# A change to a kernel

A Trainium2 kernel in raw Bass. Each change is traced through the code before it is run; then its result is given, and at the end why.

## The inputs

From the reference program:

~~~python
D_MODEL = 1024
BATCH = 1
SEQ = 256
DEPTH = 2
N_MIXERS = 2
N_EVEN = (DEPTH + 1) // 2
N_ODD = DEPTH // 2
ALPHA = (2.0 * DEPTH) ** 0.25
BETA_INIT = (8.0 * DEPTH) ** -0.25
LN_EPS = 1e-5
GDN_K_HEADS = 4
GDN_V_HEADS = 8
GDN_HEAD_K = 128
GDN_HEAD_V = 128
GDN_KDIM = GDN_K_HEADS * GDN_HEAD_K
GDN_VDIM = GDN_V_HEADS * GDN_HEAD_V
GDN_CONV = 4
GDN_CHUNK = 64
GDN_QKV = 2 * GDN_KDIM + GDN_VDIM
GDN_IN = GDN_QKV + GDN_VDIM + 2 * GDN_V_HEADS
GDN_EPS = 1e-6
SWA_Q_HEADS = 16
SWA_KV_HEADS = 2
SWA_GROUP = SWA_Q_HEADS // SWA_KV_HEADS
SWA_HEAD_DIM = 64
SWA_WINDOW = 128
SWA_BLOCK = 128
SWA_QDIM = SWA_Q_HEADS * SWA_HEAD_DIM
SWA_KVDIM = SWA_KV_HEADS * SWA_HEAD_DIM
SWA_IN = SWA_QDIM + 2 * SWA_KVDIM
REL_BUCKETS = 32
REL_MAX_DIST = 128
FFN_DIM = 2816
N_EXPERTS = 8
TOP_K = 2
EXPERT_DIM = 3584
N_HEADS = 8
HEAD_DIM = 128
ATTN_WIDTH = N_HEADS * HEAD_DIM
IDX_HEADS = 16
IDX_DIM = 64
TOPK_MAX = 256
Q_BLOCK = 128
D_RNN = 1408
RNN_BLOCKS = 16
CONV_WIDTH = 4
LRU_C = 8.0
def setup_inputs(seed=0):
    out = dict(first_inputs(seed))
    for name, value in second_inputs(seed + 1).items():
        if name != "x":
            out[name + "_2"] = value
    return out
def setup_inputs(seed=0):
    import zlib
    import numpy as np
    out = dict(_drawn_inputs(seed))
    spreads = {}
    factors = {'a_norm_w': 4.74,
     'b_b_in': 3.161,
     'b_sinks': 3.87,
     'norm_g_2': 3.681,
     'conv_b_2': 3.017,
     'b_rg_2': 8.0,
     'b_ig_2': 8.0,
     'final_g_2': 2.776}
    for name, (base, spread) in spreads.items():
        noise = np.random.default_rng([zlib.crc32(name.encode()), seed]).standard_normal(out[name].shape)
        drawn = base * np.exp(spread * noise) if base else spread * noise
        out[name] = __import__('jax').numpy.asarray(drawn.astype(out[name].dtype))
    for name, factor in factors.items():
        out[name] = (out[name] * factor).astype(out[name].dtype)
    return out
~~~

## The kernel

This version passes the check below. Parts that the changes do not touch are left out, as marked.

~~~python
from contextlib import ExitStack
import concourse.bass as bass
from concourse import mybir
from concourse.alu_op_type import AluOpType as ALU
F32 = mybir.dt.float32
F32R = mybir.dt.float32r
I32 = mybir.dt.int32
U32 = mybir.dt.uint32
ACT = mybir.ActivationFunctionType
ALL = slice(None)
AX_X = mybir.AxisListType.X
T = 256
# ... lines 13 to 16 left out
NEG = -1.0e30
RAW = 6
PIECES = 5
MORE_PIECES = 9
WINDOW_PIECES = 7
FAST = 4 * 2048 + 512 + 2048 + 2048
# ... lines 23 to 29 stand in the diff
SHARED = {
    "pe_start": ("par", "band"),
    "pe_norms": ("g_sums", "sums"),
    "pe_turned": ("k_turned", "v_turned"),
    "pe_decay": ("kk", "kq", "g_rows"),
    "pe_inverse": ("inv_t", "inv_a", "inv", "w"),
    "pe_chunks": ("v_new", "kv", "out_sum"),
    "pe_attention": ("scores", "p_turned", "pv"),
    "pe_index": ("rot", "iw_turned", "dots"),
# ... lines 39 to 43 left out
    "act_gates": ("b_exp", "rk", "g_exp", "a_exp", "ln", "kds", "egc", "dl", "lam_exp", "sin", "cos", "top2_exp"),
    "act_conv": ("tap0", "silu", "squares"),
# ... lines 46 to 51 left out
    "act_index": ("iw", "ikw", "relu", "swap"),
    "act_columns": ("iq", "xr", "q", "k", "v", "ga_th", "gr_th", "ma", "mb"),
# ... lines 54 to 67 left out
    "dve_index": ("sin_sign", "rot_sin", "ik_cos", "roped", "weighed", "kept"),
# ... lines 69 to 71 left out
    "dve_columns": ("ga", "gr", "ya"),
# ... lines 73 to 85 left out
    def up(self, name, *key, by=1):
        family = FAMILY.get(name, name)
        n = self.count[family] = self.count.get(family, 0) + by
        self.value[name, key] = n
        return self.sem(name), by
    def at(self, name, *key):
        if self.dry:
            return self.sem(name), 1
        return self.sem(name), self.value[name, key] if key or name != "dve" else self.count[name]
class Dry:
# ... lines 96 to 99 left out
    def __gt__(self, other):
# ... lines 101 to 105 left out
class Lane:
    def __init__(self):
        self.back = []
    def tick(self, n=1):
        for _ in range(n):
# ... lines 111 to 113 left out
            try:
                next(g)
# ... lines 116 to 118 left out
    def step(self, nb, pace, also):
        if pace:
            self.tick(pace(nb))
        if also and nb % 2:
            next(also, None)
# ... lines 124 to 129 left out
class Weights:
# ... lines 131 to 148 left out
    def assign(self):
        slots = {i: None for i in range(self.first)}
        age = {i: -1 for i in slots}
        self.after = {None: []}
        live = self.first
        state = [0, None]
        bars = [x for kind, x in self.order if kind == "bar"] + [len(self.pieces)]
        def fill():
            while state[0] < bars[0]:
                x = self.pieces[state[0]]
# ... lines 159 to 163 left out
                self.after.setdefault(state[1], []).append(state[0])
                state[0] += 1
        fill()
        for n, (kind, x) in enumerate(self.order):
            if kind == "use":
                state[1] = last = x
# ... lines 170 to 173 left out
            elif kind == "bar":
                bars.pop(0)
                last, state[1] = state[1], "bar"
# ... lines 177 to 183 left out
        assert state[0] == len(self.pieces)
# ... lines 185 to 199 left out
def _program(nc, ctx, p, out):
    S = Signals(nc, ctx)
    up, at = S.up, S.at
# ... lines 203 to 207 left out
    with nc.sbuf_tensor("work", [128, WORK], F32) as work:
# ... lines 209 to 211 left out
    bank = [ctx.enter_context(nc.psum_tensor(f"bank{i}", [128, 512], F32)) for i in range(8)]
    def dram(name, shape):
        return nc.dram_tensor(name, shape, F32, kind="Internal").ap()
    class Stack:
        at = 0
    def take(n):
        a = Stack.at
# ... lines 219 to 225 stand in the diff
    vb, sk = take(128), take(16)
    LD = v3(take(256), 2)
    LT = take(24)
    eps = {"ln": LT[:, 16:17], "h": LT[:, 17:18]}
    base = Stack.at
    def C(k):
        return consts[:, k * 128:(k + 1) * 128]
    ident, ones = C(C_ID), C(C_ONE)
# ... lines 234 to 242 left out
    Stack.at = base
# ... lines 244 to 272 left out
    N1.S, N1.KR = heads(X[:, 0, :]), heads(X[:, 1, :])
# ... lines 274 to 286 left out
    def chunk_rows(c):
        return slice(64 * (c % 2), 64 * (c % 2) + 64)
# ... lines 289 to 294 left out
    Stack.at = base
# ... lines 296 to 302 left out
    Stack.at = base
# ... lines 304 to 316 left out
    Stack.at = base
    B2.cosA, B2.sinA, B2.cosI, B2.sinI = (take(T) for _ in range(4))
# ... lines 319 to 334 left out
    rt = take(256)
    B2.tmp = take(4 * T + 4 + 176 + 64)
    N4.lg, N4.sel, N4.gate, N4.rank, N4.rank2 = (v3(rt[:, 16 * i:16 * i + 16], 2) for i in range(5))
    N4.mx, N4.m1 = (v3(rt[:, 16 * i:16 * i + 16], 2) for i in (5, 6))
    N4.left = v4(rt[:, 192:224], 2, 2)
    N4.g01 = v3(rt[:, 128:132], 2)
    N4.oh = v4(rt[:, 144:176], 2, 2)
    N4.cnt = rt[:, 176:184]
    N4.cm = rt[:, 184:185]
# ... lines 344 to 347 left out
    Stack.at = B2.base
    L2.KT, L2.IQ = v3(take(8 * T), 8), v3(take(8 * T), 8)
    L2.rb = take(4096)
    L2.IK = take(T)
    L2.iwv = v3(LD[:, 0, 0:32], 2)
    L2.m8 = v3(take(16), 2)
    L2.st = take(64)
    Stack.at = max(Stack.at, WORK - FAST)
    at_fast = Stack.at - (WORK - FAST)
    L2.QT = v3(take(8 * T), 8)
    L2.VV = v3(take(2 * D), 2)
    pT = take(2 * 512)
    L2.GA = v3(take(8 * T), 8)
    L2.GR = v3(take(11 * T), 11)
    L2.A2 = tuple(v3(fast[:, at_fast + i:at_fast + i + 8 * T], 8) for i in (0, 5120))
    L2.R2 = tuple(v3(fast[:, at_fast + i:at_fast + i + 11 * T], 11) for i in (2048, 7168))
    L2.rl = v3(take(2 * 512), 2)
    sw = take(2 * 4 * 88)
    L2.XC, L2.AA, L2.TH, L2.XS = (v3(L2.rb[0:88, 1024 * i:1024 * i + 1024], 4) for i in range(4))
    L2.WR = sw[0:88, :].rearrange("p (a c d) -> p a c d", a=2, c=4)
    L2.pT = v3(pT, 2)
    L2.s0, L2.s1 = pT[:, 0:128], pT[:, 128:384]
    L2.rt = v3(take(2 * 512), 2)
    L2.ikw = L2.rl[0:80, 1, 0:T]
    L2.bufs = [L2.rl[:, 0, :], L2.rl[:, 1, :], L2.rt[:, 0, :], L2.rt[:, 1, :]]
    L2.MA, L2.MB = L2.IQ, L2.KT
    L2.keep = (B2.keep[:, 0:128], B2.keep[:, 128:384])
    L2.hv = v3(L2.rb[:, 0:11 * T], 11)
    class HN:
# ... lines 377 to 379 left out
        junk = L2.GA[:, 0:4, :].rearrange("p a b -> p (a b)")
# ... lines 381 to 387 left out
    def one(q):
# ... lines 389 to 530 left out
    def sync_program(sp):
# ... lines 532 to 539 left out
        sp.dma_start(ident, p["c_main"][:, 0:128]).then_inc(*up("const", by=16))
# ... lines 541 to 544 left out
        sp.dma_start(consts[:, 128:], p["c_main"][:, 128:]).then_inc(*up("const_more", by=16))
# ... lines 546 to 552 left out
        with sp.If(flag > 0):
# ... lines 554 to 556 left out
            sp.wait_ge(*at("cos", 1))
# ... lines 558 to 571 left out
    def pool_program(gp):
# ... lines 573 to 583 left out
        gp.dma_start(scr_band, em[0:16, :].unsqueeze(1).broadcast_to([16, 16, 384])).then_inc(*up("band_out", 0, by=16))
        def level(lv):
            for gi in range(4):
# ... lines 587 to 590 left out
                gp.tensor_tensor(N1.LEV[lv % 3][gi], N1.E[gi][:, 0], G_LEVEL(lv).unsqueeze(1).broadcast_to([128, 4, 64]), ALU.mult).then_inc(*up("level", lv, gi))
# ... lines 592 to 605 left out
        for gi in range(4):
            t, hg = gi // 2, gi % 2
            gp.wait_ge(*at("g_exps", gi))
            gp.wait_ge(*at("silu", 2))
# ... lines 610 to 618 left out
        for t in range(2):
# ... lines 620 to 622 left out
            gp.tensor_tensor(zz, zz, N1.nw.unsqueeze(1).broadcast_to([128, 8, 128]), ALU.mult).then_inc(*up("z_scaled", t))
# ... lines 624 to 647 left out
        gp.wait_ge(*at("cos", 1))
# ... lines 649 to 710 left out
    def tensor_program(pe):
        lane = Lane()
        tick = lane.tick
        busy = {}
        def claim(b):
            if b in busy:
                pe.wait_ge(*at(*busy[b]))
# ... lines 718 to 724 left out
        def fm(tiles, xt, banks, ev, ticks=0, pace=None, also=None, pairs=iter(())):
            n = len(tiles)
            for nb, i in enumerate(range(0, n, 2)):
                m = min(2, n - i)
                b = banks[nb % len(banks)]
                for j in range(m):
                    x = tiles[i + j]
                    _, w = piece_view(W, x)
                    pe.wait_ge(*at("lo", x))
                    if j == 0:
                        claim(b)
                    for k in range(8):
                        k_ = mm3(bank[b][:, j * T:(j + 1) * T], sl(w, ALL, k), sl(xt, ALL, k), k == 0, k == 7)
                    k_.then_inc(*up("used", x))
                    if j + 1 < m:
                        tick(ticks // 2)
                busy[b] = (*ev, i)
                next(pairs, None)
                tick(ticks - ticks // 2 if m == 2 else ticks)
                lane.step(nb, pace, also)
# ... lines 745 to 759 left out
        def rm(blocks, xt, banks, ev, ticks=0, c0=0, each=0, also=None):
# ... lines 761 to 849 left out
        busy[5] = ("par_rows",)
        def first_part():
            def each(o, l, r):
                for j in range(4):
                    for c in range(2):
                        rs = chunk_rows(c)
# ... lines 856 to 889 left out
            def v_turn(n):
                pe.wait_ge(*at("silu", 8 + 2 * n))
# ... lines 892 to 943 left out
            pe.wait_ge(*at("silu", 2))
# ... lines 945 to 947 left out
            for gi in range(4):
# ... lines 949 to 951 left out
                for j in range(4):
                    for c in range(2):
                        rs = chunk_rows(c)
# ... lines 955 to 969 left out
            for t in range(2):
                b = 3 + 3 * t
                for i in range(8):
                    if i % 4 == 0:
                        pe.wait_ge(*at("upd", 5, 2 * t + i // 4))
                    for c in range(2):
                        rs = chunk_rows(c)
# ... lines 977 to 1002 left out
        busy[4] = ("ba",)
# ... lines 1004 to 1006 left out
        busy[5] = ("band_em",)
# ... lines 1008 to 1029 left out
        def own(c, hg):
            t, rs = c // 2, slice(64 * (c % 2), 64 * (c % 2) + 64)
# ... lines 1032 to 1049 left out
        for c in range(4):
            t, rs = c // 2, slice(64 * (c % 2), 64 * (c % 2) + 64)
# ... lines 1052 to 1259 left out
        busy[4] = ("swa_k",)
        narrow(bank[5], T_sv, 128, 5)
        busy[5] = ("swa_v",)
# ... lines 1263 to 1311 left out
        busy[5] = ("logits",)
# ... lines 1313 to 1317 left out
        pe.matmul(bank[7][:, 8:16], C(C_LT), sel[:, 1, :], start=False, stop=True)
        pe.matmul(bank[7][:, 16:24], ones, sel[:, 0, :], start=True, stop=False)
        pe.matmul(bank[7][:, 16:24], ones, sel[:, 1, :], start=False, stop=True).then_inc(*up("counts"))
        busy[7] = ("ranked",)
        def experts(o, W_, gu, dn, side):
# ... lines 1323 to 1365 left out
            def down(n):
                e, g = STEPS[n]
                pe.wait_ge(*at(o + "lo_h", n))
                if n == NS - 1:
                    for h in range(2):
                        for j, x in enumerate(dn[n]):
# ... lines 1372 to 1374 left out
                            k = mm3(bank[4 + h][:, :], sl(N4.hT[n % 2], ALL, j), sl(w, ALL, 0, slice(512 * h, 512 * h + 512)), False, j == 3)
# ... lines 1376 to 1381 left out
                for j, x in enumerate(dn[n]):
                    _, w = piece_view(W_, x)
                    pe.wait_ge(*at(o + "lo", x))
                    for h in range(2):
                        if g == 0 and j == 0:
                            claim(4 + h)
                        k = mm3(bank[4 + h][:, :], sl(N4.hT[n % 2], ALL, j), sl(w, ALL, 0, slice(512 * h, 512 * h + 512)), g == 0 and j == 0, g == 6 and j == 3)
# ... lines 1389 to 1415 left out
            for n in range(NS + 3):
# ... lines 1417 to 1425 left out
                elif g == 2 and n > 2:
# ... lines 1427 to 1461 left out
        with pe.If(flag > 0):
# ... lines 1463 to 1465 left out
            pe.wait_ge(*at("cos", 1))
# ... lines 1467 to 1473 left out
        def h_cols(l, t):
            pe.wait_ge(*at("h_rows", l, t))
            pe.wait_ge(*at("h_diag", l, t))
            for g in range(2):
                b = h_bank(t, g)
                claim(b)
                for j in range(4):
                    cs = slice((4 * g + j) * 128, (4 * g + j + 1) * 128)
                    k = pe.matmul(bank[b][:, j * 128:(j + 1) * 128], HN.G[l][:, t, cs], LD[:, t, :], start=True, stop=True)
                k.then_inc(*up("cols", ("h", l), t, g))
                busy[b] = ("lo_x", ("h", l), t, g)
        for l in range(2):
            t_ = T_l[l]
# ... lines 1487 to 1504 stand in the diff
                busy[5] = ("ik_cos", l)
                claim(4)
                for t in range(2):
# ... lines 1508 to 1517 stand in the diff
                    wd = 128 * (n + 1)
                    nh = 512 // wd
                    for g in range(0, 16, 2 * nh):
                        claim(4)
                        claim(5)
                        for i in range(nh):
                            for par in range(2):
                                rs, h = slice(64 * par, 64 * par + 64), g + par + 2 * i
                                k = pe.matmul(bank[4 + par][:, i * wd:(i + 1) * wd], L2.IQ[rs, h // 2, n * 128:n * 128 + 128], L2.IK[rs, 0:wd], start=True, stop=True)
# ... lines 1527 to 1534 left out
            def qk2(u, q, o, l=l):
                hs, wd, n = u
                pe.wait_ge(*at("roped", l, "k", 6))
                return pe.matmul(o, L2.QT[:, hs[q], n * 128:n * 128 + 128], L2.KT[:, hs[q], 0:wd], start=True, stop=True)
# ... lines 1539 to 1565 left out
            rn, ix, at_ = rnn_steps(), index_steps(), attention_steps()
# ... lines 1567 to 1575 left out
            fm(t_["iq"], XT, (2, 3, 0, 1), ("iq", l))
            lane.back[:] = [ix]
            fm(t_["xr"], XT, (2, 3, 0, 1), ("xr", l), ticks=2)
            rm(t_["v1"], XT, (0, 1), ("v", l), c0=1, each=1, also=rn)
            fm(t_["q"], XT, (2, 3, 0, 1), ("q", l), ticks=2, also=rn)
            fm(t_["k"], XT, (2, 3, 0, 1), ("k", l), ticks=2, also=rn)
            fm(t_["ga"], XT, (0, 1, 2, 3), ("ga", l), ticks=2, also=rn)
            lane.finish(ix)
            lane.back[:] = [at_]
            fm(t_["gr"], XT, (0, 1), ("gr", l), ticks=2, also=rn)
            fm(t_["ma"], XT, (0, 1), ("ma", l), ticks=2, pairs=rn)
            lane.finish(at_)
            lane.back[:] = [rn]
            fm(t_["mb"], XT, (0, 1, 2, 3), ("mb", l), pace=lambda nb: 1)
            lane.finish(rn)
            pe.wait_ge(*at("ga_lo", l, 3))
            fm(t_["ya"], L2.A2, (0, 1, 2, 3), ("ya", l))
# ... lines 1593 to 1604 left out
    def swa_cols(t, j):
        n = 2 if t else 4
        return slice(n * j, n * j + n), slice(t * 128, (t + 1) * 128)
# ... lines 1608 to 1612 left out
    def scalar_program(a):
        lane = Lane()
        tick = lane.tick
        def hi(W_, o, x):
# ... lines 1617 to 1622 left out
            a.copy(dst[0], src).then_inc(*up(o + "hi", x))
        def after(x, W_=W, o=MAIN):
            for y in W_.after.get(x, ()):
                hi(W_, o, y)
        def fm(tiles, evac, ticks=0, pace=None, also=None, pairs=iter(())):
            n = len(tiles)
            for nb, i in enumerate(range(0, n, 2)):
                m = min(2, n - i)
                for j in range(m):
                    after(tiles[i + j])
                    if j + 1 < m:
                        tick(ticks // 2)
                evac(i, m, nb, tiles[i + m - 1])
                next(pairs, None)
                tick(ticks - ticks // 2 if m == 2 else ticks)
                lane.step(nb, pace, also)
# ... lines 1639 to 1643 left out
        def rm(blocks, evac, ticks=0, c0=0, each=0, also=None):
            for c, mine in enumerate(blocks, c0):
                for q, x in enumerate(mine):
                    after(x)
                    tick(each)
                    if also and q == 3:
                        next(also, None)
                for t in range(2):
                    evac(t, c, mine[-1])
                    tick(ticks)
# ... lines 1654 to 1658 left out
        def cols_hi(n, dst, t):
            for g in range(2):
                a.wait_ge(*at("cols", n, t, g))
                a.copy(dst[0][:, 4 * g:4 * g + 4, t * 128:(t + 1) * 128], v3(bank[6 + g][:, :], 4)).then_inc(*up("hi_x", n, t, g))
        def root_table(n):
            a.activation(LT[:, 18 + n:19 + n], eps["ln"], ACT.Sqrt)
        def residual_norm(n, junk, tail):
# ... lines 1666 to 1677 left out
            for t in TILES[n]:
                for g in range(2):
                    a.wait_ge(*at("cols", n, t, g))
                    a.copy(XT[0][:, 4 * g:4 * g + 4, t * 128:(t + 1) * 128], v3(bank[6 + g - 2 * t][:, :], 4)).then_inc(*up("hi_x", n, t, g))
# ... lines 1682 to 1705 left out
        def silu(i0):
            a.wait_ge(*at("taps", 3, i0))
            a.activation(conv_pair(i0), conv_pair(i0), ACT.Silu).then_inc(*up("silu", i0))
        def squares(i0):
            a.wait_ge(*at("silu", i0))
# ... lines 1711 to 1713 left out
        def first_part():
            def k_rows(t):
# ... lines 1716 to 1718 left out
                a.copy(N1.KR[:, 4 * t:4 * t + 4, :], v3(bank[5][:, :], 4)).then_inc(*up("k_rows", t))
# ... lines 1720 to 1733 left out
            def inv_m(lv):
                for gi in range(4):
                    a.wait_ge(*at("inv_a", lv, gi))
                    a.copy(N1.M[gi], v3(bank[3 + gi % 2][:, 0:256], 4)).then_inc(*up("inv_m", lv, gi))
# ... lines 1738 to 1768 left out
            for gi in range(4):
                a.wait_ge(*at("inv_t", gi))
                a.copy(N1.ST[gi][:, 1], v3(bank[3 + gi % 2][:, 0:256], 4)).then_inc(*up("inv_tt", gi))
# ... lines 1772 to 1834 left out
        def o_hi(t, g):
# ... lines 1836 to 1838 left out
            a.copy(N1.OT[0][:, 4 * g:4 * g + 4, t * 128:(t + 1) * 128], v3(bank[6 + g][:, :], 4)).then_inc(*up("hi_x", "o", t, g))
        for c in range(4):
            t, rs = c // 2, slice(64 * (c % 2), 64 * (c % 2) + 64)
            a.wait_ge(*at("v_new", c, 1))
            a.copy(N1.VB[rs, 8 * t + 4:8 * t + 8, :], v3(bank[1][rs, :], 4)).then_inc(*up("v_rows_a", c))
# ... lines 1844 to 1858 left out
        for gi, (c0, m) in enumerate(N2.groups):
            for j in range(m):
# ... lines 1861 to 1870 left out
                a.copy(N2.hT[gi % 2][0][:, j, :], s_).then_inc(*up("h_hi", nb))
# ... lines 1872 to 1876 left out
        def attend(units, n0, st, pT, bt, d=0):
# ... lines 1878 to 1888 left out
            def turn(i):
# ... lines 1890 to 1893 left out
                a.copy(pT[:, i % 2, :], bank[b][:, :]).then_inc(*up("pT", n0, i))
# ... lines 1895 to 1925 left out
        def hi_o(t, j):
# ... lines 1927 to 1929 left out
            a.copy(XT[0][:, ks, ts], N3.oT[:, ks, ts]).then_inc(*up("hi_o", t, j))
        g = swa_steps()
        lane.back.append(g)
        fm(T_sq, lambda i, m, nb, x: None, ticks=2)
# ... lines 1934 to 1942 left out
        def experts(o, W_, gu, dn, side):
            def gather(e, hf):
                s = e % 2
                a.wait_ge(*at(o + "gathered", e, hf))
                if hf == 0:
                    if e > 1:
                        a.wait_ge(*at(o + "used", gu[7 * (e - 2) + 6][-1]))
                    elif o == MAIN:
                        a.wait_ge(*at("used", T_rt))
                a.copy(N4.xg[s][0][:, 4 * hf:4 * hf + 4, :], v3(bank[6 if (e, hf) == (0, 1) else 7][:, :], 4)).then_inc(*up(o + "hi_g", e, hf))
            def picked(e):
# ... lines 1954 to 1957 left out
                a.copy(N4.PT[:, e % 2, :, :], v3(bank[7][:, 0:256], 2))
                a.copy(N4.gs[:, e % 2:e % 2 + 1], bank[7][:, 256:257]).then_inc(*up(o + "pt", e))
            def silu(n):
                bb = 2 * (n % 2)
                a.wait_ge(*at(o + "used", gu[n][3]))
                if n > 1:
                    a.wait_ge(*at(o + "hh", n - 2))
                a.activation(N4.sg[:, n % 2, :], bank[bb][:, :], ACT.Silu).then_inc(*up(o + "sg", n))
            def turn(n):
# ... lines 1967 to 1969 left out
                elif o == MAIN:
                    a.wait_ge(*at("used", T_bout[-1]))
                a.copy(N4.hT[n % 2][0], v3(bank[6][:, :], 4)).then_inc(*up(o + "hi_h", n))
# ... lines 1973 to 1989 left out
            for n in range(NS + 3):
# ... lines 1991 to 2000 left out
                if n < NS:
                    silu(n)
# ... lines 2003 to 2016 left out
        def setup_steps():
# ... lines 2018 to 2027 left out
            for i, (co, si) in enumerate(((B2.cosA, B2.sinA), (B2.cosI, B2.sinI))):
                a.wait_ge(*at("angle", i))
                a.activation(si, an, ACT.Sin).then_inc(*up("sin", i))
                a.wait_ge(*at("co_angle", i))
                a.activation(co, rr, ACT.Sin).then_inc(*up("cos", i))
# ... lines 2033 to 2037 left out
        with a.If(flag > 0):
# ... lines 2039 to 2041 left out
            a.wait_ge(*at("cos", 1))
# ... lines 2043 to 2057 left out
        def h_norm(l):
# ... lines 2059 to 2069 left out
            for t in range(2):
# ... lines 2071 to 2074 left out
                elif l:
                    h_deviation(l, t)
                    his(*((1, 3), (3, 5))[t])
                for g in range(2):
                    a.wait_ge(*at("cols", ("h", l), t, g))
                    a.copy(XT[0][:, 4 * g:4 * g + 4, t * 128:(t + 1) * 128], v3(bank[h_bank(t, g)][:, :], 4)).then_inc(*up("hi_x", ("h", l), t, g))
# ... lines 2081 to 2083 left out
        for l in range(2):
            t_ = T_l[l]
            def to(dst, name, b0=0, l=l):
                def f(i, m, nb, x):
                    a.wait_ge(*at("used", x))
                    a.copy(dst[:, i:i + m, :], pair((nb + b0) % 4, i, m)).then_inc(*up(name, l, i))
                return f
            def tanh_to(dst, name, banks, extra=(), l=l):
                def f(i, m, nb, x):
                    a.wait_ge(*at("used", x))
                    if i == 0:
                        for e in extra:
# ... lines 2096 to 2105 stand in the diff
                    nh = 512 // (128 * (n + 1))
                    for g in range(0, 16, 2 * nh):
                        for par in range(2):
                            a.wait_ge(*at("dots", l, nr))
                            if nr > 1:
                                a.wait_ge(*at("weighed", l, nr - 2))
                            a.activation(L2.rl[:, nr % 2, :], bank[4 + nr % 2][:, :], ACT.Relu).then_inc(*up("relu", l, nr))
# ... lines 2113 to 2127 stand in the diff
                    yield
                for i, _ in enumerate(attend(DSA_UNITS, l, L2.st, L2.pT, (4,), 2)):
                    yield
                    if i in (2, 4, 6, 8, 9):
                        yield
            def rnn_steps(l=l):
# ... lines 2134 to 2156 left out
                    yield
            def v_evac(t, c, x, l=l):
                a.wait_ge(*at("used", x))
                a.copy(L2.VV[:, t, 512 * c:512 * c + 512], bank[t][:, :]).then_inc(*up("v", l, c, t))
            rn, ix, at_ = rnn_steps(), index_steps(), attention_steps()
            rm(t_["v0"], v_evac)
# ... lines 2163 to 2169 stand in the diff
            fm(t_["q"], to(L2.QT, "q", 2), ticks=2, also=rn)
            fm(t_["k"], to(L2.KT, "k", 2), ticks=2, also=rn, pairs=swaps("q", L2.QT))
            fm(t_["ga"], tanh_to(L2.GA, "ga_th", 4), ticks=2, also=rn, pairs=swaps("k", L2.KT))
            lane.finish(ix)
            lane.back[:] = [at_]
            fm(t_["gr"], tanh_to(L2.GR, "gr_th", 2, [(f"xr_out{i}", l) for i in range(3)]), ticks=2, also=rn)
            fm(t_["ma"], tanh_to(L2.MA, "ma", 2), ticks=2, pairs=rn)
            lane.finish(at_)
            for j in range(4):
                a.wait_ge(*at("scores", l, 5))
                a.wait_ge(*at("o_cols", l, 2 + j))
                a.copy(L2.A2[0][:, 2 * j:2 * j + 2, :], L2.GA[:, 2 * j:2 * j + 2, :]).then_inc(*up("ga_hi", l, j))
            lane.back[:] = [rn]
            fm(t_["mb"], tanh_to(L2.MB, "mb", 4), pace=lambda nb: 1)
            lane.finish(rn)
            def hr_hi(i, m, nb, x, l=l):
                if i in (0, 2):
                    h = i // 2
                    a.wait_ge(*at("hr_gated", l, h))
                    a.copy(L2.R2[0][:, LONG[h], :], L2.GR[:, LONG[h], :]).then_inc(*up("hr_hi", l, h))
            fm(t_["ya"], hr_hi)
            def merge(i, m, nb, x, l=l):
# ... lines 2192 to 2194 left out
                a.copy(XT[0][:, i:i + 2, :], L2.MB[:, i:i + 2, :]).then_inc(*up("hi_merge", l, i))
# ... lines 2196 to 2207 left out
    def vector_program(v):
# ... lines 2209 to 2214 left out
        def after(x, W_=W, o=MAIN):
# ... lines 2216 to 2218 left out
        def fm(tiles, evac, ticks=0, pace=None, also=None, pairs=iter(())):
            n = len(tiles)
            for nb, i in enumerate(range(0, n, 2)):
                m = min(2, n - i)
                for j in range(m):
                    after(tiles[i + j])
                    if j + 1 < m:
                        tick(ticks // 2)
                if evac:
                    evac(i, m, nb, tiles[i + m - 1])
                next(pairs, None)
                tick(ticks - ticks // 2 if m == 2 else ticks)
                lane.step(nb, pace, also)
# ... lines 2232 to 2236 left out
        def rm(blocks, ticks=0, c0=0, each=0, also=None):
            for c, mine in enumerate(blocks, c0):
                for q, x in enumerate(mine):
                    after(x)
                    tick(each)
                    if also and q == 3:
                        next(also, None)
                for t in range(2):
                    tick(ticks)
# ... lines 2246 to 2253 left out
        def residual_norm(n, gb, P, ends, x_in=None, between=0):
            rest = list(LATE_LO[n])
            halves_ = [slice(512 * h, 512 * h + 512) for h in range(2)]
            for i, t in enumerate(TILES[n]):
# ... lines 2258 to 2262 left out
                    v.scalar_tensor_tensor(X[:, t, cs], X[:, t, cs], ALPHA, bank[2 * t + h][:, :], ALU.mult, ALU.add, accum_out=q[:, h:h + 1]).then_inc(*up("add", n, t, h))
# ... lines 2264 to 2274 left out
                v.tensor_scalar(LD[:, t, :], ident, q[:, 5:6], None, ALU.mult).then_inc(*up("ln_diag", n, t))
# ... lines 2276 to 2324 left out
        def gate_inputs():
# ... lines 2326 to 2333 left out
            v.tensor_tensor(t1, bav[:, :, 8:16], N1.ab[:, 8:16].unsqueeze(1).broadcast_to([128, 2, 8]), ALU.add).then_inc(*up("dve"))
# ... lines 2335 to 2338 left out
        def pairs(x, t):
# ... lines 2340 to 2342 left out
        def first_part():
            def diff(gi):
# ... lines 2345 to 2347 left out
                for c in range(2):
                    rs = chunk_rows(c)
                    v.tensor_tensor(e[rs, 1], v3(bank[3 + hg][:, :], 4)[rs, :, 64 * c:64 * c + 64], gc[rs, t, 4 * hg:4 * hg + 4].unsqueeze(2).broadcast_to([64, 4, 64]), ALU.subtract).then_inc(*up("g_diff", gi))
# ... lines 2351 to 2354 left out
            def lower(gi):
# ... lines 2356 to 2358 left out
                v.tensor_tensor(e, e, G_MASKS.unsqueeze(2).broadcast_to([128, 2, 4, 64]), ALU.mult).then_inc(*up("dve"))
# ... lines 2360 to 2366 left out
                v.tensor_tensor(e[:, 0], e[:, 0], N1.beta2[:, t, 4 * hg:4 * hg + 4].unsqueeze(2).broadcast_to([128, 4, 64]), ALU.mult).then_inc(*up("a_m", gi))
# ... lines 2368 to 2380 left out
            v.tensor_tensor(g_, t1, ea.unsqueeze(1).broadcast_to([128, 2, 8]), ALU.mult).then_inc(*up("g"))
# ... lines 2382 to 2390 left out
            for t in range(2):
                v.tensor_tensor(by_pairs(N1.beta2, t), by_pairs(beta, t), pairs(N1.rk2, t), ALU.mult).then_inc(*up("dve"))
# ... lines 2393 to 2398 left out
            for t in range(2):
                v.tensor_tensor(by_pairs(N1.vbf, t), by_pairs(beta, t), pairs(N1.rk, t), ALU.mult).then_inc(*up("vbf"))
# ... lines 2401 to 2417 left out
            for gi in range(4):
                v.wait_ge(*at("level", 0, gi))
                v.tensor_tensor(N1.ST[gi][:, 0], G_ONE.unsqueeze(1).broadcast_to([128, 4, 64]), N1.LEV[0][gi], ALU.subtract).then_inc(*up("tm", gi))
# ... lines 2421 to 2461 left out
        def o_ss(t):
            v.wait_ge(*at("o_sq", t, 1))
            s4 = ss[t].rearrange("p (k r) -> p k r", r=2)
            v.scalar_tensor_tensor(s4, s4, 1.0 / 128, pairs(N1.cq, t), ALU.mult, ALU.add).then_inc(*up("o_ss", t))
        def o_gated(t):
# ... lines 2467 to 2471 left out
            v.tensor_tensor(Ot, Ot, ss[t].unsqueeze(2).broadcast_to([128, 8, 128]), ALU.mult).then_inc(*up("o_gated", t))
        for c in range(4):
            t, rs = c // 2, slice(64 * (c % 2), 64 * (c % 2) + 64)
            v.wait_ge(*at("v_new", c, 0))
            v.tensor_copy(N1.VB[rs, 8 * t:8 * t + 4, :], v3(bank[0][rs, :], 4)).then_inc(*up("v_rows", c))
# ... lines 2477 to 2582 left out
        v.tensor_tensor(N3.vv, vv2[:, :, 0, :], vb.unsqueeze(1).broadcast_to([128, 2, 128]), ALU.add).then_inc(*up("dve"))
# ... lines 2584 to 2614 left out
        fm(T_sq, swa_q, ticks=2)
# ... lines 2616 to 2672 left out
        def experts(o, W_, gu, dn, rk, side):
# ... lines 2674 to 2730 left out
            for n in range(NS + 3):
# ... lines 2732 to 2741 left out
                elif g == 2 and n > 2:
# ... lines 2743 to 2760 left out
        def setup_steps():
# ... lines 2762 to 2785 left out
            for i in range(2):
                if i:
                    v.wait_ge(*at("sin", 0))
# ... lines 2789 to 2799 left out
                if i:
                    v.wait_ge(*at("cos", 0))
# ... lines 2802 to 2811 left out
        with v.If(flag > 0):
# ... lines 2813 to 2815 left out
            v.wait_ge(*at("cos", 1))
# ... lines 2817 to 2835 left out
        def h_diag(l, t):
            h_over(l, t)
            v.tensor_scalar(LD[:, t, :], ident, LT[:, 8 * t + 6:8 * t + 7], None, ALU.mult).then_inc(*up("h_diag", l, t))
# ... lines 2839 to 2862 left out
        h_gains(0, 1)
        h_lows(0, 0, 1)
        h_diag(0, 1)
        h_lows(0, 1, 2)
        h_low(0, 0)
        h_lows(0, 2, 4)
# ... lines 2869 to 2919 stand in the diff
                    wd = 128 * (n + 1)
                    nh = 512 // wd
                    first = True
                    for g in range(0, 16, 2 * nh):
                        for par in range(2):
                            v.wait_ge(*at("relu", l, nr))
                            for i in range(nh):
                                h = g + par + 2 * i
                                src = L2.rl[:, nr % 2, i * wd:(i + 1) * wd]
# ... lines 2929 to 2937 left out
                bg = L2.rl[:, 0, 0:128]
# ... lines 2939 to 2960 left out
            def dsa_mask(u):
                return L2.keep[u[2]].unsqueeze(1).broadcast_to([128, len(u[0]), u[1]])
            def dsa_evac(u, b, l=l):
                hs, wd, n = u
                nh = len(hs)
                ga = L2.GA[:, hs[0]:hs[0] + nh, n * 128:n * 128 + 128]
                v.wait_ge(*at("ga", l, 6))
                return v.scalar_tensor_tensor(ga, ga, 0.25, v3(bank[b][:, 0:nh * 128], nh), ALU.mult, ALU.mult)
# ... lines 2969 to 2995 left out
            def silu(dst, name, banks, l=l):
                def f(i, m, nb, x):
                    d = dst[:, i:i + m, :]
                    v.wait_ge(*at(name + "_th", l, i))
                    v.scalar_tensor_tensor(d, d, 1.0, bank[nb % banks][:, 0:m * T].rearrange("p (a b) -> p a b", a=m), ALU.add, ALU.mult).then_inc(*up(name, l, i))
                return f
            def gated(h, l=l):
                v.wait_ge(*at("hr_in", l))
                v.wait_ge(*at("gr", l, 10))
                ks = LONG[h]
                v.scalar_tensor_tensor(L2.GR[:, ks, :], L2.GR[:, ks, :], 0.25, L2.hv[:, ks, :], ALU.mult, ALU.mult).then_inc(*up("hr_gated", l, h))
            def hr_lo(h, l=l):
                ks = LONG[h]
                v.wait_ge(*at("hr_hi", l, h))
# ... lines 3010 to 3023 stand in the diff
            fm(t_["ma"], None, ticks=2, pairs=rn)
            lane.finish(at_)
            for j in range(4):
                v.wait_ge(*at("ga_hi", l, j))
                v.tensor_tensor(L2.A2[1][:, 2 * j:2 * j + 2, :], L2.GA[:, 2 * j:2 * j + 2, :], L2.A2[0][:, 2 * j:2 * j + 2, :].bitcast(F32), ALU.subtract).then_inc(*up("ga_lo", l, j))
            lane.back[:] = [rn]
            fm(t_["mb"], None, pace=lambda nb: 1)
            lane.finish(rn)
            def ya(i, m, nb, x, l=l):
# ... lines 3033 to 3038 left out
                elif i == 2:
                    gated(1)
                    hr_lo(0)
                elif i == 4:
                    hr_lo(1)
            fm(t_["ya"], ya)
# ... lines 3045 to 3078 left out
    S.dry, S.count = False, {}
# ... lines 3080 to 3101 left out
def constants():
    import numpy as np
    i = np.arange(128)
    f = np.float32
    col, row = i[None, :], i[:, None]
    eye = (row == col).astype(f)
    def rot(n):
        m = np.zeros((128, 128), f)
        for o in range(128):
            b, r = o // n * n, o % n
            if r < n // 2:
                m[b + r + n // 2, o] = -1.0
# ... lines 3114 to 3120 stand in the diff
    r6, c6 = row % 64, np.arange(64)[None, :]
    gdn += [(r6 > c6).astype(f), (r6 <= c6).astype(f)]
    for lv in range(6):
        gdn.append(((r6 >> (lv + 1) == c6 >> (lv + 1)) & ((r6 >> lv) % 2 == 1) & ((c6 >> lv) % 2 == 0)).astype(f))
    gdn.append((r6 == c6).astype(f))
    oh = np.zeros((32, 384), f)
    em = np.full((16, 384), NEG, f)
# ... lines 3128 to 3130 left out
    ia = f(10000.0) ** (-np.arange(0, 128, 2, dtype=f) / f(128))
    ii = f(10000.0) ** (-np.arange(0, 64, 2, dtype=f) / f(64))
    rope = np.stack([np.tile(ia, 2), np.tile(ii, 4), np.full(128, np.pi / 2, f), np.zeros(128, f)], 1).astype(f)
    return {"c_main": np.concatenate(main, 1), "c_gdn": np.concatenate(gdn, 1), "c_oh": oh, "c_em": em, "c_rope": rope}
_CONSTS = ["c_main", "c_gdn", "c_oh", "c_em", "c_rope"]
def kernel(**inputs):
    import numpy as _np
    import concourse.bacc as _bacc
    from concourse import mybir as _mybir
    from concourse.bass_utils import run_bass_kernel_spmd as _run
# ... lines 3141 to 3151 left out
~~~

## The check

Each version is built for the chip and then run in the instruction-level simulator with its race detector on. The run must end, and the outputs must be finite and agree with the reference within bounds. A version can fail by a data race, a semaphore race, a deadlock, NaN or inf, wrong values, a read of memory that it has not written, or a refusal by the build. The simulator fills memory that was never written with NaN and refuses most reads of bytes that still belong to an earlier tile. The race detector takes semaphore waits and drains, with what follows from them, as order. Queue order serves between TensorE's matmuls and transposes, except in the row-tile case below; on another engine it does not order a compute instruction's write after an earlier compute instruction's read, whatever the distance. It also counts as data races, when nothing orders them, two engines on one PSUM bank and 32-partition quadrant, reads included; two matmuls from different row tiles of one tiling mode into one bank and quadrant; and two Pool instructions in which different Q7 cores both read or both write the same 16 partitions, the cores being counted from each operand's start partition. A wait on an engine's compute instruction covers its earlier compute instructions. Most reads of SBUF or PSUM bytes last written under another tensor's name are refused, padding included.

## Change 1, to the kernel above

~~~diff
--- before.py
+++ after.py
@@ -23,7 +23,7 @@
 WORK = 26560
 NE = 8
 FE = 3584
-C_ID, C_ONE, C_ROTA, C_ROTI, C_TRIL, C_LT, C_IOTA = range(7)
+C_ID, C_ONE, C_HALF, C_TRIL, C_LT, C_IOTA = range(6)
 CONV_BANK = {4: 0, 6: 1, 0: 2, 2: 0, 8: 1, 10: 2, 12: 0, 14: 1}
 Z_BANKS = ((2, 0), (1, 2))
 O_Q, O_K, O_V, O_GA, O_IQ, O_IK, O_IW, O_XR, O_GR, O_MA, O_MB = 0, 1024, 2048, 3072, 4096, 5120, 5184, 5200, 6608, 8016, 9040
@@ -219,7 +219,7 @@
         Stack.at += n
         assert Stack.at <= WORK, Stack.at
         return work[:, a:a + n]
-    consts = take(7 * 128)
+    consts = take(6 * 128)
     X = v3(take(2 * D), 2)
     XT = tuple(v3(cols_[:, i, :], 8) for i in range(2))
     CWB = take(74)
@@ -1487,18 +1487,10 @@
             if l == 0:
                 h_cols(0, 0)
                 h_cols(0, 1)
-            def rope(Xt, n, rotc, name, odd=0, l=l):
-                for i in range(0, n, 2):
-                    m = min(2, n - i)
-                    b = 4 + (i // 2 + odd) % 2
-                    claim(b)
-                    pe.matmul(bank[b][:, 0:m * T], rotc, Xt[:, i:i + m, :].rearrange("p a b -> p (a b)"), start=True, stop=True).then_inc(*up("rot", l, name, i))
-                    busy[b] = ("rot_sin", l, name, i)
-                    yield
             def index_steps(l=l):
                 pe.wait_ge(*at("ikw", l))
                 claim(5)
-                for j, m in enumerate((ident, C(C_ROTI))):
+                for j, m in enumerate((ident, C(C_HALF))):
                     for rs in (slice(0, 64), slice(64, 128)):
                         k = pe.matmul(bank[5][rs, j * T:(j + 1) * T], m[0:64, 0:64], L2.ikw[0:64, :], start=True, stop=True)
                 k.then_inc(*up("rot", l, "ik", 0))
@@ -1508,10 +1500,8 @@
                     k = pe.matmul(bank[4][:, 16 * t:16 * t + 16], L2.ikw[64:80, t * 128:(t + 1) * 128], ident[64:80, 64:80], start=True, stop=True)
                 k.then_inc(*up("iw_turned", l))
                 busy[4] = ("iw", l)
-                pe.wait_ge(*at("iq", l, 6))
-                yield
-                yield from rope(L2.IQ, 8, C(C_ROTI), "iq")
-                yield
+                for _ in range(3):
+                    yield
                 pe.wait_ge(*at("roped", l, "iq", 6))
                 nr = 0
                 for n in (1, 0):
@@ -2096,10 +2086,29 @@
                             a.wait_ge(*at(*e))
                     a.activation(dst[:, i:i + m, :], pair(nb % banks, i, m), ACT.Tanh, scale=0.5).then_inc(*up(name, l, i))
                 return f
+            def swaps(name, Xt, l=l):
+                h = 32 if name == "iq" else 64
+                if name == "iq":
+                    yield
+                for i in range(0, 8, 2):
+                    r_ = L2.rt[:, i // 2 % 2, :].rearrange("p (a b) -> p a b", a=2)
+                    a.wait_ge(*at(name, l, i))
+                    if i > 2:
+                        a.wait_ge(*at("roped", l, name, i - 4))
+                    elif name != "iq" or l:
+                        a.wait_ge(*at("roped", *{"iq": (l - 1, "k"), "q": (l, "iq"), "k": (l, "q")}[name], i + 4))
+                    for r in range(0, 128, 2 * h):
+                        one, other = slice(r, r + h), slice(r + h, r + 2 * h)
+                        a.copy(r_[one], Xt[other, i:i + 2, :])
+                        k = a.copy(r_[other], Xt[one, i:i + 2, :])
+                    k.then_inc(*up("swap", l, name, i))
+                    yield
+            iq_swaps = swaps("iq", L2.IQ)
             def index_steps(l=l):
+                next(iq_swaps)
                 a.wait_ge(*at("iw_turned", l))
                 a.mul(L2.iwv, v3(bank[4][:, 0:32], 2), 0.03125).then_inc(*up("iw", l))
-                for _ in range(6):
+                for _ in range(3):
                     yield
                 nr = 0
                 for n in (1, 0):
@@ -2113,15 +2122,6 @@
                             nr += 1
                             yield
                 for r in range(9):
-                    yield
-            def swaps(name, Xt, l=l):
-                for i in range(0, 8, 2):
-                    r_ = L2.rt[:, i // 2 % 2, :].rearrange("p (a b) -> p a b", a=2)
-                    a.wait_ge(*at(name, l, i))
-                    a.wait_ge(*(at("roped", l, name, i - 4) if i > 2 else at("roped", l, "q", i + 4) if name == "k" else at("roped", l, "iq", 4 + i)))
-                    for rs, other in ((slice(0, 64), slice(64, 128)), (slice(64, 128), slice(0, 64))):
-                        k = a.copy(r_[rs], Xt[other, i:i + 2, :])
-                    k.then_inc(*up("swap", l, name, i))
                     yield
             def attention_steps(l=l):
                 for _ in range(4):
@@ -2163,7 +2163,7 @@
             after(t_["ikw"])
             a.wait_ge(*at("used", t_["ikw"]))
             a.copy(L2.ikw, bank[4][0:80, 0:T]).then_inc(*up("ikw", l))
-            fm(t_["iq"], to(L2.IQ, "iq", 2))
+            fm(t_["iq"], to(L2.IQ, "iq", 2), pairs=iq_swaps)
             lane.back[:] = [ix]
             fm(t_["xr"], to(L2.GR, "xr", 2), ticks=2)
             rm(t_["v1"], v_evac, c0=1, each=1, also=rn)
@@ -2869,51 +2869,34 @@
         h_low(0, 1)
         h_lows(0, 4, 5)
         cosA, sinA, cosI, sinI = B2.cosA, B2.sinA, B2.cosI, B2.sinI
-        v.wait_ge(*at("cos", 1))
-        v.tensor_scalar(sinA[0:64, :], sinA[0:64, :], -1.0, None, ALU.mult).then_inc(*up("sin_sign"))
-        v.wait_ge(*at("sin_sign"))
         for l in range(2):
             t_ = T_l[l]
-            def rope(Xt, n, cos, sin, name, odd=0, l=l, state=[None, None]):
-                for i in range(0, n, 2):
-                    m, s = min(2, n - i), (i // 2 + odd) % 2
-                    x2 = Xt[:, i:i + m, :]
-                    r_ = L2.rt[:, s, 0:m * T].rearrange("p (a b) -> p a b", a=m)
-                    v.wait_ge(*at("rot", l, name, i))
-                    if state[s]:
-                        v.wait_ge(*at(*state[s]))
-                    v.tensor_tensor(r_, bank[4 + s][:, 0:m * T].rearrange("p (a b) -> p a b", a=m), sin.unsqueeze(1).broadcast_to([128, m, T]), ALU.mult).then_inc(*up("rot_sin", l, name, i))
-                    v.tensor_tensor(x2, x2, cos.unsqueeze(1).broadcast_to([128, m, T]), ALU.mult).then_inc(*up("dve"))
-                    v.wait_ge(*at("dve"))
-                    v.wait_ge(*at("rot_sin", l, name, i))
-                    v.tensor_tensor(x2, x2, r_, ALU.add).then_inc(*up("roped", l, name, i))
-                    state[s] = ("roped", l, name, i)
+            def swapped(Xt, name, cos, sin, l=l):
+                if name == "iq":
                     yield
-            def swapped(Xt, name, l=l):
                 for i in range(0, 8, 2):
                     x2 = Xt[:, i:i + 2, :]
                     r_ = L2.rt[:, i // 2 % 2, :].rearrange("p (a b) -> p a b", a=2)
                     v.wait_ge(*at("swap", l, name, i))
-                    v.tensor_tensor(r_, r_, sinA.unsqueeze(1).broadcast_to([128, 2, T]), ALU.mult).then_inc(*up("dve"))
-                    v.tensor_tensor(x2, x2, cosA.unsqueeze(1).broadcast_to([128, 2, T]), ALU.mult).then_inc(*up("dve"))
+                    v.tensor_tensor(r_, r_, sin.unsqueeze(1).broadcast_to([128, 2, T]), ALU.mult).then_inc(*up("dve"))
+                    v.tensor_tensor(x2, x2, cos.unsqueeze(1).broadcast_to([128, 2, T]), ALU.mult).then_inc(*up("dve"))
                     v.wait_ge(*at("dve"))
                     v.tensor_tensor(x2, x2, r_, ALU.add).then_inc(*up("roped", l, name, i))
                     yield
+            iq_ropes = swapped(L2.IQ, "iq", cosI, sinI)
             tril = C(C_TRIL)
             s0, s1 = L2.s0, L2.s1
             def index_steps(l=l):
-                v.wait_ge(*at("cos", 1))
-                r_ = L2.rt[:, 1, 0:T]
+                next(iq_ropes)
+                r_ = L2.rl[:, 1, 0:T]
                 v.wait_ge(*at("rot", l, "ik", 0))
                 v.tensor_tensor(r_, bank[5][:, T:2 * T], sinI, ALU.mult).then_inc(*up("rot_sin", l, "ik", 0))
                 v.tensor_tensor(L2.IK, bank[5][:, 0:T], cosI, ALU.mult).then_inc(*up("ik_cos", l))
                 v.wait_ge(*at("ik_cos", l))
                 v.tensor_tensor(L2.IK, L2.IK, r_, ALU.add).then_inc(*up("roped", l, "ik", 0))
                 v.wait_ge(*at("roped", l, "ik", 0))
-                yield
-                yield from rope(L2.IQ, 8, cosI, sinI, "iq")
-                yield
-                yield
+                for _ in range(4):
+                    yield
                 v.wait_ge(*at("iw", l))
                 nr = 0
                 for n, sc in ((1, s1), (0, s0)):
@@ -3010,14 +2993,19 @@
                 v.tensor_tensor(L2.R2[1][:, ks, :], L2.GR[:, ks, :], L2.R2[0][:, ks, :].bitcast(F32), ALU.subtract).then_inc(*up("hr_lo", l, h))
             rn, ix, at_ = rnn_steps(), index_steps(), attention_steps()
             rm(t_["v0"])
+            if l == 0:
+                v.wait_ge(*at("cos", 1))
+                for i, x in enumerate((sinA[0:64, :], sinI[0:32, :], sinI[64:96, :])):
+                    v.tensor_scalar(x, x, -1.0, None, ALU.mult).then_inc(*up("sin_sign", i))
+                v.wait_ge(*at("sin_sign", 2))
             after(t_["ikw"])
-            fm(t_["iq"], None)
+            fm(t_["iq"], None, pairs=iq_ropes)
             lane.back[:] = [ix]
             fm(t_["xr"], None, ticks=2)
             rm(t_["v1"], c0=1, each=1, also=rn)
             fm(t_["q"], None, ticks=2, also=rn)
-            fm(t_["k"], None, ticks=2, also=rn, pairs=swapped(L2.QT, "q"))
-            fm(t_["ga"], silu(L2.GA, "ga", 4), ticks=2, also=rn, pairs=swapped(L2.KT, "k"))
+            fm(t_["k"], None, ticks=2, also=rn, pairs=swapped(L2.QT, "q", cosA, sinA))
+            fm(t_["ga"], silu(L2.GA, "ga", 4), ticks=2, also=rn, pairs=swapped(L2.KT, "k", cosA, sinA))
             lane.finish(ix)
             lane.back[:] = [at_]
             fm(t_["gr"], silu(L2.GR, "gr", 2), ticks=2, also=rn)
@@ -3114,7 +3102,7 @@
             else:
                 m[b + r - n // 2, o] = 1.0
         return m
-    main = [eye, np.ones((128, 128), f), rot(128), rot(64), (col <= row).astype(f), (row < col).astype(f),
+    main = [eye, np.ones((128, 128), f), np.abs(rot(64)), (col <= row).astype(f), (row < col).astype(f),
             np.broadcast_to(col, (128, 128)).astype(f)]
     same = (row // 64 == col // 64)
     gdn = [(same & (row <= col)).astype(f), same.astype(f)]
~~~

### Trace

1. The diff, hunk by hunk.
 - Constants: seven blocks become six. `C_ROTA` and `C_ROTI` go and `C_HALF` comes; `consts = take(6 * 128)`.
 - TensorE: the generator `rope` goes. The `ik` rotation uses `C(C_HALF)`. The wait on `("iq", l, 6)` goes, and three bare yields take the place of the `rope` steps.
 - ScalarE: `swaps` now serves `iq` too (h = 32). `index_steps` begins with `next(iq_swaps)`, and its yields drop from 6 to 3.
 - ScalarE `fm(t_["iq"], ...)` gets `pairs=iq_swaps`.
 - VectorE: `rope` goes; `swapped` takes cos and sin; `index_steps` begins with `next(iq_ropes)`. The scratch `r_` for `ik` moves from `L2.rt[:, 1, 0:T]` to `L2.rl[:, 1, 0:T]`.
 - VectorE: the sign flip moves behind `rm(t_["v0"])` for l == 0 and now covers `sinI` as well.
 - `constants()`: `main` gets `np.abs(rot(64))` for the two rotations.

2. Do the constants still line up? The list is eye, ones, half swap, tril, lt, iota: six blocks in the order of the six names. `consts[:, 128:]` and `c_main[:, 128:]` are both 640 wide. Space only shrinks, by 128 columns. From `L2.QT` on, 2048+2048+1024+2048+2816+1024+704+1024 = 12736 columns are taken, within FAST = 12800, and the `max` with WORK − FAST keeps `at_fast` non-negative.

3. Is the arithmetic the same? Before, for r < 32 in each group of 64, the result was x·cos − x[r+32]·sin. Now the unsigned half swap is multiplied by sin with rows 0:32 and 64:96 negated, which gives the same number. Rows r ≥ 32 use +x[r−32] and unchanged sin. For `q` and `k`, `sinA[0:64]` is still negated. The three flips come after the wait on `("cos", 1)`, and `("sin_sign", 2)` is awaited before `iq_ropes` or `ix` first runs. The values agree.

4. Do the generators step evenly? `fm(t_["iq"])` has 8 tiles, so 4 calls of `next(pairs)`. On ScalarE call 1 is the bare yield and calls 2 to 4 make swaps 0, 2 and 4; swap 6 is the `next(iq_swaps)` in `index_steps`. VectorE matches with ropes 0, 2, 4, then 6. Neither generator is exhausted.

5. Can the `iq` swaps deadlock? Swap 4 waits on `("roped", l, "iq", 0)`. VectorE makes that in its second pair, after swap 0, which ScalarE issued two pairs earlier. For l = 1, swaps 0 and 2 wait on `("roped", 0, "k", 4)` and `("roped", 0, "k", 6)`, both from the layer before. No cycle shows. The copies start at partitions 0, 32, 64 and 96, 32 rows each, and SBUF operands of ScalarE are allowed.

6. Who else uses the new scratch bytes? `L2.ikw = L2.rl[0:80, 1, 0:T]`: rows 0 to 79 of exactly the columns that `r_ = L2.rl[:, 1, 0:T]` names. The old scratch was in `rt`, apart from it.
 TensorE reads `ikw` twice in its first `index_steps` trip: rows 0:64 for four matmuls that end in `up("rot", l, "ik", 0)`, then, after `claim(4)`, rows 64:80 for two matmuls that end in `up("iw_turned", l)`.
 VectorE does `v.wait_ge(*at("rot", l, "ik", 0))` and then writes all 128 rows of `r_`, rows 64:80 included.

7. Is the `iw_turned` read ordered before that write? "rot" and "iw_turned" share the family `pe_index`. If `rot ik` has count c, `iw_turned` has c+1, and VectorE waits for c only.
 Its wait just before, in `next(iq_ropes)`, is `("swap", l, "iq", 6)`. ScalarE issues swap 6 before its own `a.wait_ge(*at("iw_turned", l))`, so that gives no order either.
 VectorE awaits `("iw", l)` only after the four yields, long after the write. The lanes first enter `ix` after the first `xr` tile on every engine, and that tile's `used` signal precedes the `ix` matmuls on TensorE.
 Nothing closes the pair: a write on VectorE and a read on TensorE of rows 64:80, columns 0:256. The Trainium skill's architecture page says that engines synchronize only through semaphores. If VectorE wins, the index weights come from rotated scratch.

8. Does TensorE still wait for the finished `IK`? The dots read `L2.IK[rs, 0:wd]` after `pe.wait_ge(*at("roped", l, "iq", 6))`. Formerly the `ik` add came before all `iq` ropes on VectorE, so that wait covered it. Now rope 6 is `next(iq_ropes)`, ahead of the `ik` instructions.
 On VectorE the order of counts is roped iq 6 = n, `rot_sin` = n+1, `ik_cos` = n+2, roped ik = n+3. TensorE waits for n, and `claim(5)` adds `("ik_cos", l)` = n+2. The add that writes `IK`, n+3, is awaited by neither, and `claim(4)` leads to ScalarE's `iw`, which knows nothing of it. The hidden lines after the dots come too late for the first read. A second unordered pair.

9. The remaining places. `relu` for nr = 1 writes `rl[:, 1, :]` after dots 1, which inherits only n+2, so the add's read of `r_` is likewise unprotected. Swaps for `q` wait on roped `iq` 4 and 6, and those for `k` on `q`, so the two `rt` slots are reused in order. The earlier users of `rt` are in lines left out.

10. Weighing. Layout, values and generator counts hold. Two unordered SBUF pairs remain, neither depending on the schedule: the scratch over `ikw` (met first, layer 0) and `IK` read before its add is awaited. The detector judges by waits rather than by luck of timing, so it should report a data race, the `ikw` pair being the earliest. Wrong values are possible too but rank behind it.

Verdict before the run: it fails with a data race (chance of passing: 4 in 100).

### Result

The version failed with a data race.

~~~text
RaceCondition: Single-core race (core 0)
WRITE(work) without proper synchronization with prior op READ(work) which is PE instruction #8124, but this WRITE is only synchronized with PE instructions through #8123.
Prior Instruction I-17711 :  PE Matmult wait:S[s_act_index]>=1 out=[dt.float32@bank4_set:[[512, 128], [1, 16]]] in=[dt.float32@work_set+1699904:[[26560, 16], [1, 16]], dt.float32@work_set+1724096:[[26560, 16], [1, 128]]] start_tensor_calc=True stop_tensor_calc=True tile_size=(32, 128) tile_position=(64, 0) 
Current Instruction I-34315 : DVE TensorTensor wait:S[s_pe_index]>=1 out=[dt.float32@work_set+24256:[[26560, 128], [1, 256]]] in=[dt.float32@bank5_set+256:[[512, 128], [1, 256]], dt.float32@work_set+4082:[[26560, 128], [1, 256]]] op=AluOpType.mult  update:S[s_dve_index]++1
~~~

## Trying a fix

Steps 6 and 7 found it: PE #8124 is the `iw_turned` matmul on `ikw` rows 64:80, and the DVE write of `r_` waits for `s_pe_index>=1`, only `rot`. The wait can name `iw_turned` instead. Steps 8 and 9 found the sibling: the dots must await `roped` `ik`.

~~~diff
--- before.py
+++ after.py
@@ -1503,5 +1503,5 @@
                 for _ in range(3):
                     yield
-                pe.wait_ge(*at("roped", l, "iq", 6))
+                pe.wait_ge(*at("roped", l, "ik", 0))
                 nr = 0
                 for n in (1, 0):
@@ -2890,5 +2890,5 @@
                 next(iq_ropes)
                 r_ = L2.rl[:, 1, 0:T]
-                v.wait_ge(*at("rot", l, "ik", 0))
+                v.wait_ge(*at("iw_turned", l))
                 v.tensor_tensor(r_, bank[5][:, T:2 * T], sinI, ALU.mult).then_inc(*up("rot_sin", l, "ik", 0))
                 v.tensor_tensor(L2.IK, bank[5][:, 0:T], cosI, ALU.mult).then_inc(*up("ik_cos", l))
~~~

`iw_turned` follows `rot` in `pe_index`, so one wait covers both reads of `ikw`. TensorE issues it before it needs VectorE's `ik` add, so no cycle arises. Awaiting that add covers rope 6, `IK`, and, through the dots, the relu that overwrites `r_`. No space or count changes. The remaining risk is earlier users of `rt` in left-out lines, now overwritten by ScalarE swaps in layer 0 without a `roped` wait; a pass remains more likely. Chance of passing: 77 in 100.

The patched version passed the check.

The run confirms that the two new waits leave nothing for the check to report, and that the `rt` risk, which rested on left-out lines, did not show; the patched version was not run on a chip. The first wait cures the `ikw` fault and keeps the scratch in `rl`. It gives up the overlap of VectorE's `ik` rotation with the `iw_turned` matmuls. No run tested the TensorE wait alone.

## Why change 1 failed

A wait for an earlier count of a family does not cover a later read counted in it. This comes from the message and from the Trainium skill's architecture page, by which engines synchronize only through semaphores. In the passing kernel the scratch was `L2.rt[:, 1, 0:T]`, clear of `ikw`. A chip could be harmed: VectorE may overwrite rows 64 to 79 before they are turned (not run).

The trace in hindsight. The forecast before the run of change 1 was right. Steps 6 and 7 decided it, with the pair that the message names; its `s_pe_index>=1` bears out step 10's layer 0.

Step 10 is false by the trace's own count in "Two unordered SBUF pairs remain": step 9 had just added a third, `relu` 1 writing `rl[:, 1, :]` against the add's read of `r_`.

Step 8's pair, the dots reading `L2.IK` before the add is awaited, follows from the waits printed in `index_steps`, but what the tiles' `lo` waits between the trips cover hangs on left-out lines; the pair is not in the message. In the patched version TensorE waits for `("roped", l, "ik", 0)` before the dots, which closes that pair and, through the dots, step 9's as well. The runs do not settle whether either would have been reported.

Step 8's "The hidden lines after the dots come too late" concerns left-out lines, and step 7's entry point of the lanes rests partly on them.

To carry over. When scratch moves onto a buffer that another engine reads in several groups, check that the writer waits for the last group, or for something ordered after it, and not only for the first. When an instruction is moved behind another on its engine, recount which later waits still cover it.
